# A change to a kernel

A Trainium2 kernel in Tile. Each change is traced through the code before it is run; then its result is given, and at the end why.

## The inputs

From the reference program:

~~~python
D_MODEL = 1024
BATCH = 1
SEQ = 1024
DEPTH = 1
CTX_LEN = 256
GRID_W = 64
W_LRU = 1024
LRU_HEADS = 16
LRU_HEAD_DIM = W_LRU // LRU_HEADS
CONV_W = 4
LRU_C = 8.0
W_FFT = 512
FFT_GROUPS = 4
FFT_GROUP_DIM = W_FFT // FFT_GROUPS
W_POOL = 512
POOL_WINDOWS = (2, 4, 8, 16)
POOL_GROUPS = len(POOL_WINDOWS)
POOL_GROUP_DIM = W_POOL // POOL_GROUPS
N_BRANCH = 3
IN_COLS = 2 * W_LRU + 2 * W_FFT + 2 * W_POOL + N_BRANCH * D_MODEL
SPLIT_POINTS = tuple(int(v) for v in np.cumsum([W_LRU, W_LRU, W_FFT, W_FFT, W_POOL, W_POOL]))
RMS_EPS = 1e-6
POS_BASE = 10000.0
kernel_name = "hybrid_rglru_fourier_pool_dit"
_first_inputs = setup_inputs
_narrow_inputs = setup_inputs
~~~

The reference program's inputs, by name, type and shape:

~~~text
x: float32 [1, 1024, 1024]
c: float32 [1, 1024]
ctx: float32 [1, 256, 1024]
c_ctx: float32 [1024]
norm_g: float32 [1, 1024]
ada_w: float32 [1, 1024, 3072]
ada_b: float32 [1, 3072]
w_in: float32 [1, 1024, 7168]
conv_w: float32 [1, 4, 1024]
conv_b: float32 [1, 1024]
lru_wa: float32 [1, 2, 16, 64, 64]
lru_ba: float32 [1, 2, 1024]
lru_wx: float32 [1, 2, 16, 64, 64]
lru_bx: float32 [1, 2, 1024]
lru_lam: float32 [1, 2, 1024]
fft_w: float32 [1, 4, 128, 128]
pool_w: float32 [1, 4, 128, 128]
pool_scale: float32 [1, 512]
proj_a: float32 [1, 1024, 1024]
proj_b: float32 [1, 512, 1024]
proj_c: float32 [1, 512, 1024]
w_out: float32 [1, 1024, 1024]
final_g: float32 [1024]
~~~

## The kernel

This version passes the check below. Parts that the changes do not touch are left out, as marked.

~~~python
from contextlib import ExitStack
import concourse.bass as bass
import concourse.tile as tile
from concourse import mybir
from concourse._compat import with_exitstack
F32 = mybir.dt.float32
F32R = mybir.dt.float32r
AF = mybir.ActivationFunctionType
ALU = mybir.AluOpType
D = 1024
T = 1024
TC = 256
NK = 8
HALF = 512
EPS = 1e-6
WINS = (2, 4, 8, 16)
O_NG, O_AB, O_CW, O_CB, O_BA, O_BX, O_LAM, O_PS = 0, 8, 32, 64, 72, 88, 104, 120
N_SMALL = 124
B_ULRU, B_ZLRU, B_UF, B_ZF, B_UP, B_ZP, B_G = 0, 8, 16, 20, 24, 28, 32
@with_exitstack
def tile_hybrid_mixer(
    ctx: ExitStack,
# ... lines 23 to 40 left out
    k_edge: bass.AP,
    k_row: bass.AP,
    k_col: bass.AP,
    out: bass.AP,
    dbg=None,
):
    nc = tc.nc
    V, S, G, PE, SP = nc.vector, nc.scalar, nc.gpsimd, nc.tensor, nc.sync
    const = ctx.enter_context(tc.tile_pool(name="const", bufs=1))
    p4 = ctx.enter_context(tc.tile_pool(name="p4", bufs=35))
    praw = ctx.enter_context(tc.tile_pool(name="praw", bufs=3))
    pwt = ctx.enter_context(tc.tile_pool(name="pw", bufs=6))
    p2 = ctx.enter_context(tc.tile_pool(name="p2", bufs=12))
    p1 = ctx.enter_context(tc.tile_pool(name="p1", bufs=3))
    pacc = ctx.enter_context(tc.tile_pool(name="pacc", bufs=4, space=bass.MemoryType.PSUM))
    pd = ctx.enter_context(tc.tile_pool(name="pd", bufs=1, space=bass.MemoryType.DRAM))
    def f4(name, shape=(128, 1024), pool=None):
        return (pool or p4).tile(list(shape), F32, tag="t4", name=name)
    def f2(name, shape=(128, 512)):
        return p2.tile(list(shape), F32, tag="t2", name=name)
    def r4(name, shape=(128, 1024), pool=None):
        return (pool or p4).tile(list(shape), F32R, tag="t4", name=name)
    def r2(name, shape=(128, 512)):
        return p2.tile(list(shape), F32R, tag="t2", name=name)
    def acc(name):
        return pacc.tile([128, 1024], F32, tag="acc", name=name)
    kept = {}
    stores, late = [], 0
    def keep(key, t, part=slice(0, 1024)):
        if key not in kept:
            kept[key] = pd.tile([128, 1024], F32, tag="k_" + key, name="k_" + key)
        stores.append((late, kept[key][:, part], t))
        if not late:
            flush_stores(0)
    def flush_stores(limit):
        while stores and stores[0][0] <= limit:
            _, o, i = stores.pop(0)
            SP.dma_start(out=o, in_=i)
    def taken(key):
        k = kept.pop(key)
        assert all(o.tensor is not k[:, 0:1].tensor for _, o, _ in stores), key
        return k
    def fetch(key, t):
        SP.dma_start(out=t, in_=taken(key))
        return t
    def f(t):
        return t.bitcast(F32)
    def act(o, i, func=AF.Identity, **kw):
        S.activation(out=o, in_=i, func=func, **kw)
    def tt(o, a, b, op):
        V.tensor_tensor(o, a, b, op=op)
    def stt(o, a, s, b, op0, op1, **kw):
        V.scalar_tensor_tensor(o, a, s, b, op0=op0, op1=op1, **kw)
    def dump(name, ap):
        if dbg is not None and name in dbg:
            SP.dma_start(out=dbg[name], in_=ap)
    def split(hi, lo, src, eng="act", low="dve"):
        if eng == "act":
            S.copy(hi, src)
        elif eng == "pool":
            G.tensor_scalar(hi, src, 1.0, 0.0, op0=ALU.mult, op1=ALU.add)
        else:
            V.tensor_copy(hi, src)
        (G if low == "pool" else V).tensor_tensor(lo, src, f(hi), op=ALU.subtract)
    class Weight:
        def __init__(self, name, src, shape=(128, NK, 128), pools=(praw, pwt, pwt)):
            self.name, self.shape, self.pools = name, shape, pools
            self.raw = f4(name + "_f", shape, pools[0])
            SP.dma_start(out=self.raw, in_=src)
        def mk(self):
            self.hi, self.lo = (r4(self.name + n, self.shape, p) for n, p in zip(("_h", "_l"), self.pools[1:]))
            return self.hi
        def low(self, eng):
            eng.tensor_tensor(self.lo, self.raw, f(self.hi), op=ALU.subtract)
            self.raw = None
        def ready(self, eng="act", low="dve"):
            if self.raw is not None:
                self.mk()
                split(self.hi, self.lo, self.raw, eng, low)
                self.raw = None
            return self
    class Queue:
        AHEAD = 2
        def __init__(self, items):
            self.items, self.made, self.pos = items, [], 0
        def load(self, n):
            while len(self.made) < min(n, len(self.items)):
                key, src, shape = self.items[len(self.made)]
                self.made.append((key, Weight(key, src, shape)))
        def start(self):
            self.load(self.AHEAD)
        def get(self, key):
            for k, w in self.made:
                if k == key:
                    return w
            raise KeyError(key)
        def take(self, key, eng="act", ahead=1, low="dve"):
            assert self.items[self.pos][0] == key, (key, self.items[self.pos][0])
            self.load(self.pos + 1 + max(self.AHEAD, ahead))
            w = self.made[self.pos][1].ready(eng, low)
            for n in range(ahead):
                if self.pos + 1 + n < len(self.made):
                    self.made[self.pos + 1 + n][1].ready(eng, low)
            self.made[self.pos] = (key, None)
            self.pos += 1
            return w
    def mm3(o, pairs, first=True, last=True):
        n = len(pairs)
        for i, (wh, wl, xh, xl) in enumerate(pairs):
            PE.matmul(out=o, lhsT=wl, rhs=xh, start=first and i == 0, stop=False)
            PE.matmul(out=o, lhsT=wh, rhs=xl, start=False, stop=False)
            PE.matmul(out=o, lhsT=wh, rhs=xh, start=False, stop=last and i == n - 1)
    sml = const.tile([128, N_SMALL], F32, name="sml")
    pos = const.tile([128, 320], F32, name="pos")
    ones = const.tile([128, 128], F32, name="ones")
    edge = const.tile([128, 26], F32, name="edge")
    eps = const.tile([128, 1], F32, name="eps")
    sc = const.tile([128, 160], F32, name="sc")
    b1 = sc[:, 0:8]
    gsc, shc = ([[const.tile([128, 1], F32, name=f"{n}{v}_{k}") for k in range(NK)] for v in range(2)]
                for n in ("gsc", "shc"))
    gtc = sc[:, 40:48]
    c8 = sc[:, 48:64]
    c4 = sc[:, 64:80]
    tmp = [sc[:, 80 + 16 * i:96 + 16 * i] for i in range(4)]
    rss = sc[:, 144:160]
    ht = {}
    ch = [None] * 2
    cl = [None] * 2
    def hs(k, h):
        return ht[k, h][:, 0:HALF], ht[k, h][:, HALF:T]
    def proj_half(o, w, h, ks=range(NK), **kw):
        mm3(o[:, h * HALF:(h + 1) * HALF],
            [(w.hi[:, k, :], w.lo[:, k, :]) + hs(k, h) for k in ks], **kw)
    def in_block(b):
        return w_in[b]
    KK = (128, NK, 128)
    def item(key):
        for pre, b in (("u", B_ULRU), ("z", B_ZLRU), ("UF", B_UF), ("ZF", B_ZF), ("UP", B_UP), ("ZP", B_ZP),
                       ("g", B_G), ("h", B_G + 8), ("i", B_G + 16)):
            if key[:-1] == pre:
                return key, in_block(b + int(key[-1])), KK
        n = int(key[-1])
        return key, {"pa": pa, "pb": pb, "pc": pc}[key[:-1]][n], KK
    ET = mybir.EngineType
    REST = {ET.DVE, ET.Activation, ET.Pool, ET.SP}
    with tc.manual_schedule(engines={ET.PE}):
        strict = ExitStack()
        strict.enter_context(tc.manual_schedule(engines=REST))
        later = []
        def flush():
            todo = later[:]
            later.clear()
            for t in todo:
                t()
        V.memset(eps, EPS)
        warm = p2.tile([128, 512], F32, tag="t2", name="warm")
        G.memset(warm, 0.5)
        G.memset(ones, 1.0)
        act(rss[:, 0:1], eps, AF.Silu)
        xt = [f4(f"x{k}") for k in range(NK)]
        sb = [f4("sb0"), None]
        ada_t, wt, cx = {}, {}, []
        H = [slice(0, HALF), slice(HALF, T)]
        def load_ada(n):
            ada_t[n] = f4(f"ada{n}")
            SP.dma_start(out=ada_t[n], in_=ada[n])
        FIRST, NEXT, LAST = ("z0", "z1", "z2", "z3"), "z4", ("z5", "z6", "z7")
        chunks = []
        def load_chunk(c):
            chunks.append(Weight(f"wc{c}", w_in[B_ZLRU:B_ZLRU + 4, :, 2 * c:2 * c + 2, :].rearrange("b p k o -> p b k o"),
                                 (128, 4, 2, 128), CHUNK_POOLS[c]))
        CHUNK_POOLS = ((praw, pwt, pwt), (praw, pwt, pwt), (praw, pwt, p4), (p4, p4, p4))
        def load_w(nm):
            wt[nm] = Weight("w" + nm, item(nm)[1], KK, (praw, p4, p4))
        crow = f4("crow", (1, 1024))
        SP.dma_start(out=crow, in_=cc[0:1, :])
        SP.dma_start(out=pos, in_=k_pos)
        for k in range(NK):
            SP.dma_start(out=xt[k], in_=xT[k])
            if k == 0:
                SP.dma_start(out=sml, in_=small)
            load_ada(8 + k)
            if k % 2 == 0:
                load_chunk(k // 2)
        SP.dma_start(out=edge, in_=k_edge)
        def add_pos(k, eng=V):
            v = xt[k].rearrange("p (r c) -> p r c", c=64)
            if k < 4:
                e = pos[:, k * 16:(k + 1) * 16].unsqueeze(2).to_broadcast([128, 16, 64])
            else:
                e = pos[:, 64 + (k - 4) * 64:64 + (k - 3) * 64].unsqueeze(1).to_broadcast([128, 16, 64])
            eng.tensor_tensor(v, v, e, op=ALU.add)
        rstd = f4("rstd")
        junk = p2.tile([128, 1024], mybir.dt.bfloat16, tag="t2", name="junk")
        bz = p1.tile([128, 8], F32, tag="t1", name="bz")
        pre_ps = acc("warm")
        def warm_up(n):
            for _ in range(n):
                PE.matmul(out=pre_ps[:, 0:512], lhsT=warm[:, 0:128], rhs=warm, start=True, stop=True)
        def rstd_part(vs, pss):
            for v, ps in zip(vs, pss):
                act(v, ps, AF.Ln, scale=1.0 / D, bias=eps)
            for v in vs:
                act(v, v, AF.Exp, scale=-0.5)
        def dot(t, v, dst):
            stt(junk, t, 1.0, sb[v], ALU.mult, ALU.mult, accum_out=dst)
        def dot_scale(k, v):
            t = ada_t.pop(8 + k)
            g = gsc[v][k]
            dot(t, v, g)
            stt(g, g, b1[:, k:k + 1], sml[:, O_NG + k:O_NG + k + 1], ALU.add, ALU.mult)
        def dot_shift(k, v):
            s_ = shc[v][k]
            dot(ada_t.pop(k), v, s_)
            tt(s_, s_, sml[:, O_AB + k:O_AB + k + 1], ALU.add)
        xs = {}
        def x_scaled(k):
            g = gsc[0][k]
            for h in range(2):
                t = xs[k, h] = r4(f"xs{k}_{h}")
                if k:
                    act(t[:, 0:HALF], xt[k][:, H[h]], scale=g)
                else:
                    V.tensor_scalar(t[:, 0:HALF], xt[k][:, H[h]], g, 0.0, op0=ALU.mult, op1=ALU.add)
                stt(t[:, HALF:T], xt[k][:, H[h]], g, f(t[:, 0:HALF]), ALU.mult, ALU.subtract)
        def h_hi(k):
            sc_, sh_ = gsc[0][k], shc[0][k]
            act(xt[k], xt[k], bias=sh_, scale=sc_)
            for h in range(2):
                ht[k, h] = r4(f"h{k}_{h}")
                S.copy(hs(k, h)[0], xt[k][:, H[h]])
        def h_lo(k, eng):
            for h in range(2):
                hi, lo = hs(k, h)
                eng.tensor_tensor(lo, xt[k][:, H[h]], f(hi), op=ALU.subtract)
        def wave(k, ws, src):
            for n in range(3):
                for nm, hi, lo in ws:
                    o = pacc_t[nm]
                    for h in range(2):
                        x = src[k, h][:, HALF:T] if n == 2 else src[k, h][:, 0:HALF]
                        PE.matmul(out=bank(o, h), lhsT=lo if n == 1 else hi, rhs=x,
                                  start=k == 0 and n == 0, stop=k == NK - 1 and n == 2)
        def chunk(k, names):
            w = chunks[k // 2]
            return [(nm, w.hi[:, b, k % 2, :], w.lo[:, b, k % 2, :]) for b, nm in enumerate(FIRST) if nm in names]
        def whole(k, names):
            return [(nm, wt[nm].hi[:, k, :], wt[nm].lo[:, k, :]) for nm in names]
        def bank(o, h):
            return o[h] if isinstance(o, list) else o[:, H[h]]
        lam = sml[:, O_LAM:O_LAM + 16]
        t0, t1, t2, t3 = tmp
        def decay_exp():
            V.tensor_scalar(t0, lam, -1.0, 0.0, op0=ALU.mult, op1=ALU.add)
            tt(t1, t0, lam, ALU.min)
            act(t1, t1, AF.Exp)
        def decay():
# ... lines 299 to 304 left out
            for n in (13, 11, 9, 7, 5, 3):
                stt(t3, t3, 1.0 / n, t2, ALU.add, ALU.mult)
            stt(t3, t3, 1.0, t1, ALU.add, ALU.mult)
            stt(t0, t3, 2.0, t0, ALU.mult, ALU.add)
            V.tensor_scalar(c8, t0, -8.0, 0.0, op0=ALU.mult, op1=ALU.add)
            V.tensor_scalar(c4, t0, 4.0, 0.0, op0=ALU.mult, op1=ALU.add)
        warm_up(1)
        for h in range(2):
            PE.matmul(out=pre_ps[:, H[h]], lhsT=ones[0:1, :], rhs=crow[:, H[h]], start=True, stop=True)
        act(sb[0], pre_ps, AF.Silu)
        V.tensor_scalar(b1, sml[:, O_AB + 8:O_AB + 16], 1.0, 0.0, op0=ALU.add, op1=ALU.add)
        crow = None
        warm_up(0)
        sqs, zv = None, {}
        pacc_t = {"z0": acc("z0"), "z1": acc("z1"), "z2": acc("z2"), "z3": acc("z3")}
        def prepare(k):
            add_pos(k, V if k else G)
            dot_scale(k, 0)
        def copy_out(nm):
            zv[nm] = [f2(f"v{nm}_{h}") for h in range(2)]
            o = pacc_t.pop(nm)
            for h in range(2):
                S.copy(zv[nm][h], bank(o, h))
        def scaled_by_norm(nm, eng=V):
            if nm not in zv:
                o = pacc_t.pop(nm)
                t = f4("v" + nm)
                zv[nm] = [t[:, H[h]] for h in range(2)]
                for h in range(2):
                    tt(zv[nm][h], bank(o, h), rstd[:, H[h]], ALU.mult)
                return
            for h in range(2):
                eng.tensor_tensor(zv[nm][h], zv[nm][h], rstd[:, H[h]], op=ALU.mult)
        def norm(k, eng):
            eng.tensor_tensor(xt[k], xt[k], rstd, op=ALU.mult)
        prepare(0)
        for k in range(NK):
            x_scaled(k)
            if k % 2 == 0:
                chunks[k // 2].ready("act", "dve" if k == 0 else "pool")
            sq = f4(f"sq{k}")
            act(sq, xt[k], AF.Square)
            if k == 0:
                sqs = sq
            elif k < NK - 1:
                G.tensor_tensor(sqs, sqs, sq, op=ALU.add)
            if k < NK - 1:
                prepare(k + 1)
                wave(k, chunk(k, FIRST), xs)
            if k == 3:
                load_ada(0)
                load_ada(1)
            if k == 4:
                load_ada(2)
                load_w(NEXT)
            if 3 < k < 7:
                dot_shift(k - 4, 0)
            if k == 5:
                load_ada(3)
            if k == 6:
                load_ada(4)
                wt[NEXT].ready("act", "pool")
        for k in range(3, 6):
            if k > 3:
                load_ada(k + 1)
            dot_shift(k, 0)
        load_w("z5")
        act(rss[:, 0:1], eps, AF.Ln)
        wave(7, chunk(7, "z2"), xs)
        copy_out("z2")
        wave(7, chunk(7, "z0"), xs)
        ps = acc("ss")
        ps = [ps[:, sl] for sl in H]
        for t in (sqs, sq):
            for h in range(2):
                PE.matmul(out=ps[h], lhsT=ones, rhs=t[:, H[h]], start=t is sqs, stop=t is sq)
        copy_out("z0")
        rstd_part([rstd[:, H[0]], rstd[:, H[1]]], ps)
        decay_exp()
        wave(7, chunk(7, "z1"), xs)
        wave(7, chunk(7, "z3"), xs)
        sqs = sq = t = None
        pacc_t[NEXT] = acc(NEXT)
        for k in range(NK):
            wave(k, whole(k, [NEXT]), xs)
            for h in range(2):
                xs.pop((k, h))
        load_ada(7)
        load_w("z6")
        load_w("z7")
        shs = p1.tile([128, NK, 2], F32R, tag="t1", name="shs")
        def shift_parts():
            sh = p1.tile([128, NK], F32, tag="t1", name="sh")
            for k in range(NK):
                V.tensor_copy(sh[:, k:k + 1], shc[0][k])
            V.tensor_copy(shs[:, :, 0], sh)
            tt(shs[:, :, 1], sh, f(shs[:, :, 0]), ALU.subtract)
        def shifted():
            psb = acc("psb")
            for k in range(NK):
                w, r = chunks[k // 2], k % 2
                for n, p in enumerate((w.hi, w.lo)):
                    PE.matmul(out=psb[0:2, 0:HALF], lhsT=shs[:, k, :], rhs=p[:, :, r, :],
                              start=k == 0 and n == 0, stop=k == NK - 1 and n == 1)
            w = wt.pop(NEXT)
            for k in range(NK):
                for n, p in enumerate((w.hi, w.lo)):
                    PE.matmul(out=psb[0:2, HALF:HALF + 128], lhsT=shs[:, k, :], rhs=p[:, k, :],
                              start=k == 0 and n == 0, stop=k == NK - 1 and n == 1)
            chunks.clear()
            return psb
        def shift_columns(psb):
            row = f4("row")
            S.copy(row[0:2, 0:640], psb[0:2, 0:640])
            for b in range(5):
                PE.matmul(out=psb[:, 640 + b:641 + b], lhsT=row[0:2, b * 128:(b + 1) * 128], rhs=ones[0:2, 0:1],
                          start=True, stop=True)
        def first_done(ns):
            for n in ns:
                nm = (FIRST + (NEXT,))[n]
                for h, v in enumerate(zv.pop(nm)):
                    act(v, v, AF.Silu, bias=bz[:, n:n + 1])
                    keep(nm, v, H[h])
        def ZA(j):
            z = f4(f"sz{j}")
            o = pacc_t.pop(f"z{j}")
            if isinstance(o, list):
                for h in range(2):
                    act(z[:, H[h]], o[h], AF.Silu)
            else:
                act(z, o, AF.Silu)
            keep(f"z{j}", z)
        rc = rstd[:, 0:TC]
        def ctx_square():
            sq = f4("sqc")
            act(sq, cx[0].rearrange("p k t -> p (k t)"), AF.Square)
            for n in range(2):
                G.tensor_tensor(sq[:, 0:HALF], sq[:, 0:HALF], sq[:, HALF:T], op=ALU.add)
                act(sq[:, HALF:T], cx[1][:, 2 * n:2 * n + 2, :].rearrange("p k t -> p (k t)"), AF.Square)
            for n in (HALF, TC):
                G.tensor_tensor(sq[:, 0:n], sq[:, 0:n], sq[:, n:2 * n], op=ALU.add)
            return sq
        def ctx_sum(sq):
            psc = acc("ssc")
            PE.matmul(out=psc[:, 0:TC], lhsT=ones, rhs=sq[:, 0:TC], start=True, stop=True)
            return psc
        def load_ctx():
            for i in range(2):
                cx.append(f4(f"cx{i}", (128, 4, TC)))
                SP.dma_start(out=cx[i], in_=cT[i])
        norm(0, V)
        norm(1, V)
        norm(2, G)
        norm(3, G)
        pacc_t["z6"] = acc("z6")
        for k in range(NK):
            h_hi(k)
            if k == 0:
                scaled_by_norm("z1")
                pacc_t["z5"] = acc("z5")
            h_lo(k, V)
            if k < 3:
                if k < 2:
                    dot_shift(k + 6, 0)
                wt[LAST[k]].ready("act", "pool" if k else "dve")
                if k:
                    norm(2 * k + 2, G)
                    norm(2 * k + 3, G)
            if k == 0:
                scaled_by_norm("z4")
                wave(0, whole(0, LAST[:1]), ht)
            elif k == 1:
                scaled_by_norm("z3")
                pacc_t["z7"] = acc("z7")
                wave(1, whole(1, LAST[:1]), ht)
                wave(0, whole(0, LAST[1:2]), ht)
                wave(1, whole(1, LAST[1:2]), ht)
            elif k == 2:
                shift_parts()
                scaled_by_norm("z0", G)
                scaled_by_norm("z2", G)
                wave(2, whole(2, LAST[:2]), ht)
                for n in range(3):
                    wave(n, whole(n, LAST[2:]), ht)
                psb = shifted()
            elif k < 7:
                wave(k, whole(k, LAST), ht)
            else:
                for nm in ("z6", "z7", "z5"):
                    wave(k, whole(k, [nm]), ht)
            if k == 5:
                shift_columns(psb)
        sb[1] = f4("sb1")
        SP.dma_start(out=sb[1], in_=cc[1:2, :].to_broadcast([128, 1024]))
        S.copy(bz[:, 0:5], psb[:, 640:645])
        ZA(6)
        act(sb[1], sb[1], AF.Silu)
        first_done((0, 1, 2))
        ZA(7)
        first_done((3, 4))
        ZA(5)
        strict.close()
        wt.clear()
        def ctx_scale(k):
            v = cx[k // 4][:, k % 4, :]
            stt(v, v, gsc[1][k], rc, ALU.mult, ALU.mult)
            act(v, v, bias=shc[1][k])
        cst, ready = {}, set()
        def ctx_dots(k):
            load_ada(8 + k)
            dot_scale(k, 1)
            ready.add(("d", k))
        def ctx_shifts(k):
            load_ada(k)
            dot_shift(k, 1)
            ready.add(("s", k))
        def ctx_squares():
            cst["sq"] = ctx_square()
        def ctx_norms():
            ps = ctx_sum(cst.pop("sq"))
            rstd_part([rc], [ps[:, 0:TC]])
            ready.add("n")
        def ctx_parts(i):
            assert "n" in ready and all({("d", k), ("s", k)} <= ready for k in range(4 * i, 4 * i + 4))
            ch[i], cl[i] = (r4(f"c{n}{i}", (128, 4, TC)) for n in "hl")
            for k in range(4 * i, 4 * i + 4):
                ctx_scale(k)
            split(ch[i], cl[i], cx[i])
            cx[i] = None
            ready.add(("c", i))
        def decays():
            decay()
            ready.add("a")
        LANES = slice(0, 64), slice(64, 128)
        DIRS = (0, 1)
        def col(v, j, d):
            return v[:, d * 8 + j:d * 8 + j + 1]
        def conv(o, u, n, j):
            act(o, u[:, 0:n], bias=sml[:, O_CB + j:O_CB + j + 1], scale=sml[:, O_CW + 16 + j:O_CW + 17 + j])
            for i in (0, 1, 3):
                cw = sml[:, O_CW + i * 8 + j:O_CW + i * 8 + j + 1]
                if i < 2:
                    stt(o[:, 2 - i:n], u[:, 0:n - 2 + i], cw, o[:, 2 - i:n], ALU.mult, ALU.add)
                else:
                    stt(o[:, 0:n - 1], u[:, 1:n], cw, o[:, 0:n - 1], ALU.mult, ALU.add)
        lrus = {}
        def lru(j):
            t = lrus[j] = {}
            def weights():
                wf = f2(f"bd{j}_f", (128, 4, 128))
                SP.dma_start(out=wf, in_=bdw[j])
                t["wh"], t["wl"] = r2(f"bd{j}_h", (128, 4, 128)), r2(f"bd{j}_l", (128, 4, 128))
                split(t["wh"], t["wl"], wf)
            def taken_in():
                t["c"] = p1.tile([128, TC], F32, tag="t1", name=f"xcc{j}")
                conv(t["c"], t.pop("cps"), TC, j)
                t["x"] = f4(f"xc{j}")
                conv(t["x"], t.pop("ps"), T, j)
            def stack(o, d, x):
                a, b = LANES[x], LANES[1 - x]
                S.copy(o[a], d[a])
                tt(o[b], d[a], f(o)[a], ALU.subtract)
            def parts():
                t["xc"] = r2(f"xs{j}", (128, 2, TC))
                for x in DIRS:
                    stack(t["xc"][:, x, :], t["c"], x)
                for x in DIRS:
                    t["xs", x] = r4(f"xs{j}_{x}")
                    stack(t["xs", x], t["x"], x)
            def both(o, n, x):
                for m, w in enumerate((t["wl"], t["wh"])):
                    PE.matmul(out=o, lhsT=w[:, n, :], rhs=x, start=m == 0, stop=m == 1)
            def bias(x, kind):
                b = (O_BA if kind == "r" else O_BX) + 2 * j + x
                return sml[:, b:b + 1]
            def gates_c():
                o = t["oc"] = acc(f"bdc{j}")
                cs = t.pop("xc")
                for n in range(4):
                    both(o[:, n * TC:(n + 1) * TC], 2 * (n % 2) + n // 2, cs[:, n % 2, :])
            def gate(x, kind):
                o = t["o", x, kind] = acc(f"bd{kind}{j}_{x}")
                for h in range(2):
                    both(o[:, H[h]], 2 * x + (kind == "i"), t["xs", x][:, H[h]])
                if kind == "i":
                    t.pop(("xs", x))
            def sigmoid_c():
                g, o = f4(f"gc{j}"), t.pop("oc")
                t["gc"] = g
                for n in range(4):
                    x, kind = n % 2, "ri"[n // 2]
                    for d in DIRS:
                        act(g[LANES[x], (2 * (n // 2) + d) * TC:(2 * (n // 2) + d + 1) * TC],
                            o[LANES[d], n * TC:(n + 1) * TC], AF.Sigmoid, bias=bias(x, kind)[LANES[d]])
                i = g[:, 2 * TC:].rearrange("p (d t) -> p d t", d=2)
                tt(i, i, t.pop("c").unsqueeze(1).to_broadcast([128, 2, TC]), ALU.mult)
            def sigmoid(x, kind):
                o = t.pop(("o", x, kind))
                for d in DIRS:
                    if not x:
                        t[kind, d] = f4(f"{kind}{j}_{d}")
                    g = t[kind, d]
                    act(g[LANES[x]], o[LANES[d]], AF.Sigmoid, bias=bias(x, kind)[LANES[d]])
                    if kind == "i" and x:
                        tt(g, g, t["x"], ALU.mult)
            def exp(d):
                assert "a" in ready
                a = t["a", d] = f4(f"a{j}_{d}")
                act(a, t["r", d], AF.Exp, scale=col(c8, j, d))
                act(t["r", d], t["r", d], AF.Tanh, scale=col(c4, j, d))
            def exp_c():
                assert "a" in ready
                a, r = f2(f"ac{j}"), t["gc"]
                t["ac"] = a
                for d in DIRS:
                    sl = slice(d * TC, (d + 1) * TC)
                    act(a[:, sl], r[:, sl], AF.Exp, scale=col(c8, j, d))
                    act(r[:, sl], r[:, sl], AF.Tanh, scale=col(c4, j, d))
            def sqrt_c():
                r = t["gc"][:, 0:2 * TC]
                act(r, r, AF.Sqrt)
            def sqrt(d):
                act(t["r", d], t["r", d], AF.Sqrt)
            def scan_c():
                a, r, i = t.pop("ac"), t["gc"][:, 0:2 * TC], t["gc"][:, 2 * TC:]
                stt(r, a, 1.0, r, ALU.add, ALU.mult)
                tt(r, r, i, ALU.mult)
                for d in DIRS:
                    sl = slice(d * TC, (d + 1) * TC)
                    run(i[:, sl], a[:, sl], r[:, sl], 0.0, d)
                t["s"] = i[:, TC - 1:TC], i[:, TC:TC + 1]
            def run(o, a, b, s, d):
                w = slice(None, None, -1 if d else 1)
                V.tensor_tensor_scan(o[:, w], a[:, w], b[:, w], s, op0=ALU.mult, op1=ALU.add)
            def scan(d):
                a, r, i = t.pop(("a", d)), t.pop(("r", d)), t["i", d]
                stt(r, a, 1.0, r, ALU.add, ALU.mult)
                tt(r, r, i, ALU.mult)
                run(i, a, r, t["s"][d], d)
            def z_load():
                t["z"] = fetch(f"z{j}", f4(f"z{j}"))
            def gated():
                z, hf, hb = t.pop("z"), t.pop(("i", 0)), t.pop(("i", 1))
                tt(hf, hf, hb, ALU.add)
                tt(z, z, hf, ALU.mult)
                keep(f"y{j}", z)
                t.clear()
                del lrus[j]
            P = lambda f, *a: lambda: f(*a)
            return dict(w=weights, in_=taken_in, sp=parts, gc=gates_c, sc=sigmoid_c, ec=exp_c, qc=sqrt_c, kc=scan_c,
# ... lines 655 to 657 left out
        def fold(g, u):
# ... lines 659 to 661 left out
            V.tensor_copy(ue[:, 0:513:512], u[:, 0:513:512])
            tt(fo[:, 513:1024], u[:, 1:512], u[:, 1023:512:-1], ALU.subtract)
            tt(u[:, 0:256], ue[:, 0:256], ue[:, 512:256:-1], ALU.add)
            tt(u[:, 256:512], ue[:, 0:256], ue[:, 512:256:-1], ALU.subtract)
            tt(u[:, 513:768], uo[:, 1:256], uo[:, 511:256:-1], ALU.subtract)
            tt(u[:, 769:1024], uo[:, 1:256], uo[:, 511:256:-1], ALU.add)
            V.tensor_copy(u[:, 768:769], uo[:, 256:257])
            V.tensor_copy(u[:, 512:513], ue[:, 256:257])
            keep(f"UF{g}", u)
        def pool(g, u):
# ... lines 672 to 674 left out
            for n in range(g + 1):
                n = 2 ** n
                cur = st[-1]
                nx = st[-2] if len(st) > 2 else f4(f"pd{g}_{n}")
                tt(nx[:, n:T], cur[:, n:T], cur[:, 0:T - n], ALU.add)
                V.tensor_copy(nx[:, 0:n], cur[:, 0:n])
                st.append(nx)
            cur = st[-1]
            sf = p1.tile([128, 16], F32, tag="t1", name=f"sf{g}")
            if hw > 1:
                V.tensor_tensor_scan(sf[:, 0:w][:, ::-1], ones[:, 0:w], u[:, T - w:T][:, ::-1], 0.0,
                                     op0=ALU.mult, op1=ALU.add)
            eo = hw - 1
            q = st[-2] if len(st) > 2 else f4(f"pq{g}")
            tt(q[:, 0:hw], cur[:, hw - 1:w - 1], edge[:, eo:eo + hw], ALU.mult)
            tt(q[:, 0:hw], q[:, 0:hw], u[:, 0:hw], ALU.subtract)
            stt(q[:, hw:T - hw + 1], cur[:, w - 1:T], 1.0 / w, u[:, hw:T - hw + 1], ALU.mult, ALU.subtract)
            if hw > 1:
                ro = 15 + sum(x // 2 - 1 for x in WINS[:g])
                tt(q[:, T - hw + 1:T], sf[:, 1:hw], edge[:, ro:ro + hw - 1], ALU.mult)
                tt(q[:, T - hw + 1:T], q[:, T - hw + 1:T], u[:, T - hw + 1:T], ALU.subtract)
            keep(f"UP{g}", q[:, 0:T])
        open_ = {}
# ... lines 698 to 726 left out
        TW = (774, 1024, 512)
        def load_tabs():
            off = 0
            for n, wd in enumerate(TW):
                lo = f4(f"tf{n}", (128, wd))
                SP.dma_start(out=lo, in_=k_tab[:, off:off + wd])
                tabs[n] = lo
                off += wd
        def split_tabs():
            for n, wd in enumerate(TW):
                raw = tabs[n]
                tabs[n] = (r4(f"th{n}", (128, wd)), r4(f"tl{n}", (128, wd)))
                split(*tabs[n], raw)
        def table(cls, b):
            if cls == 0:
                n, sl = 0, slice(b * 258, (b + 1) * 258)
            elif cls < 3:
                n, sl = 1, slice((cls - 1) * 512 + b * 256, (cls - 1) * 512 + (b + 1) * 256)
            else:
                n, sl = 2, slice(b * 256, (b + 1) * 256)
            assert isinstance(tabs[n], tuple)
            return tabs[n][0][:, sl], tabs[n][1][:, sl]
        pq = {}
        def load_dft():
            pq["cg"] = f4("cg", (128, 256))
            SP.dma_start(out=pq["cg"], in_=k_mat[:, 256:512])
            pq["fw"] = f4("fw", (128, 512))
            SP.dma_start(out=pq["fw"], in_=gw[:, 0, :, :].rearrange("p g o -> p (g o)"))
        def group_dft():
            cg, fw = pq["cg"], pq["fw"]
            pq["h"], pq["l"] = [], []
            ps = acc("pq")
            for n in range(2):
                PE.matmul(out=ps[:, H[n]], lhsT=cg[:, n * 128:(n + 1) * 128], rhs=fw, start=True, stop=True)
                hi, lo = r2(f"pqh{n}"), r2(f"pql{n}")
                split(hi, lo, ps[:, H[n]])
                pq["h"].append(hi)
                pq["l"].append(lo)
        ff = {}
        def load_fold(g):
            w = fetch(f"UF{g}", f4(f"fo{g}"))
            fh, fl = r4(f"fh{g}"), r4(f"fl{g}")
            ex = p1.tile([128, 2, 128], F32R, tag="t1", name=f"ex{g}")
            V.tensor_scalar(ex, ones.unsqueeze(1).to_broadcast([128, 2, 128]), 0.0, 0.0, op0=ALU.mult, op1=ALU.add)
            split(ex[:, 0, 0:1], ex[:, 1, 0:1], w[:, 512:513], "dve")
            V.memset(w[:, 512:513], 0.0)
            split(fh, fl, w)
            ff["f", g] = (fh, fl, ex)
        def S1(g):
# ... lines 776 to 786 left out
            xe = p1.tile([128, 2, 128], F32R, tag="t1", name=f"xe{g}")
# ... lines 788 to 790 left out
        def bsplit(y, name):
            h, l = r4(name + "h"), r4(name + "l")
            split(h, l, y)
            return h, l
# ... lines 795 to 820 left out
        def load_poolw():
            raw = f2("pwf")
            SP.dma_start(out=raw, in_=gw[:, 1, :, :].rearrange("p g o -> p (g o)"))
            pw["h"], pw["l"] = r2("pwh"), r2("pwl")
            split(pw["h"], pw["l"], raw)
        def load_pool(g):
            q = fetch(f"UP{g}", f4(f"pp{g}"))
            ff["p", g] = r4(f"ph{g}"), r4(f"pl{g}")
            split(*ff["p", g], q)
        zs = {}
        def load_z(b, g):
            zs[b, g] = fetch(f"Z{b.upper()}{g}", f4(f"z{b}{g}"))
        def MP(g):
            ph, pl = ff.pop(("p", g))
            o = acc(f"mp{g}")
            sl = slice(g * 128, (g + 1) * 128)
            for h in range(2):
                mm3(o[:, H[h]], [(pw["h"][:, sl], pw["l"][:, sl], ph[:, H[h]], pl[:, H[h]])])
            y = zs.pop(("p", g))
            stt(y, o, sml[:, O_PS + g:O_PS + g + 1], y, ALU.mult, ALU.mult)
            ysc[g] = bsplit(y, f"c{g}")
        macc, gates = {}, {}
        def load_gate(b, d):
            gates[b, d] = fetch("hig"[b] + str(d), f4(f"gt{b}_{d}"))
# ... lines 845 to 866 left out
        def load_y(k):
            y = fetch(f"y{k}", f4(f"yf{k}"))
            yh[k], yl[k] = r4(f"yh{k}"), r4(f"yl{k}")
            split(yh[k], yl[k], y)
        mtot = {}
        def load_m(d):
            mtot[d] = fetch(f"m{d}", f4(f"mt{d}"))
            load_gate(2, d)
        mh, ml = [None] * 8, [None] * 8
        def merge(d, o):
            g, m = gates.pop((2, d)), mtot.pop(d)
            tt(g, g, o, ALU.mult)
            tt(m, m, g, ALU.add)
            mh[d], ml[d] = r4(f"mh{d}"), r4(f"ml{d}")
            split(mh[d], ml[d], m)
        woh, wol = [None] * 8, [None] * 8
        wof = {}
        def load_wo(k):
            wof[k] = Weight(f"wo{k}", wo[k], (128, 1024), (praw,) + ((pwt, pwt) if k < 3 else (p4, p4)))
        def split_wo(k):
            w = wof.pop(k).ready()
            woh[k], wol[k] = w.hi, w.lo
        diag, gt = {}, {}
        def load_ident():
            diag["i"] = p1.tile([128, 128], F32, tag="t1", name="ident")
            SP.dma_start(out=diag["i"], in_=k_mat[:, 128:256])
        def gate_rows():
            assert gate["n"] == 8
            ps = acc("gt")
            gt["b"] = f4("gtb")
            for h in range(2):
                dg = f2(f"dg{h}", (128, 4, 128))
                tt(dg, diag["i"].unsqueeze(1).to_broadcast([128, 4, 128]),
                   gtc[:, 4 * h:4 * h + 4].unsqueeze(2).to_broadcast([128, 4, 128]), ALU.mult)
                PE.matmul(out=ps[:, H[h]], lhsT=ones, rhs=dg.rearrange("p d c -> p (d c)"), start=True, stop=True)
            S.copy(gt["b"], ps)
        def load_sbg():
            gate["s"] = f4("sbg")
            SP.dma_start(out=gate["s"], in_=cc[0:1, :].to_broadcast([128, 1024]))
            act(gate["s"], gate["s"], AF.Silu)
        gate = dict(n=0)
        def gate_step(d):
            t = f4(f"adg{d}")
            SP.dma_start(out=t, in_=ada[16 + d])
            stt(t, t, 1.0, gate["s"], ALU.mult, ALU.mult, accum_out=gtc[:, d:d + 1])
            tt(gtc[:, d:d + 1], gtc[:, d:d + 1], sml[:, O_AB + 16 + d:O_AB + 17 + d], ALU.add)
            gate["n"] += 1
            if d == 7:
                del gate["s"]
        def halves(*keys):
            return [(k, h) for k in keys for h in range(2)]
# ... lines 918 to 920 left out
        LRU_AT = {}
# ... lines 922 to 938 left out
        def on(u, func, *a, table=ev):
            u = pos_of[u] if not isinstance(u, int) else u
            table.setdefault(u, []).append(lambda: func(*a))
# ... lines 942 to 950 left out
        AT = (("w", 0), ("in_", 1), ("sp", 1), ("gc", 4), ("g0r", 4), ("sc", 4), ("g0i", 5), ("s0r", 5), ("g1r", 6),
# ... lines 952 to 1005 left out
        strict.enter_context(tc.manual_schedule(engines=REST))
# ... lines 1007 to 1011 left out
        def load_res(i):
            xp[i] = f4(f"xr{i}", pool=praw)
            er = f2(f"er{i}")
            SP.dma_start(out=xp[i], in_=xn[i * 128:(i + 1) * 128, :])
            for r in range(2):
                SP.dma_start(out=er[r * 64:(r + 1) * 64, :],
                             in_=k_row[2 * i + r:2 * i + r + 1, :].to_broadcast([64, 512]))
            G.tensor_tensor(xp[i][:, 0:512], xp[i][:, 0:512], er, op=ALU.add)
            G.tensor_tensor(xp[i][:, 512:1024], xp[i][:, 512:1024], colt, op=ALU.add)
# ... lines 1021 to 1023 left out
        def WO(i, ks, first, last):
            if first:
                po[i] = acc(f"o{i}")
            for h in range(2):
                sl = slice(h * HALF, (h + 1) * HALF)
                mm3(po[i][:, sl], [(mh[k][:, i * 128:(i + 1) * 128], ml[k][:, i * 128:(i + 1) * 128],
                                    woh[k][:, sl], wol[k][:, sl]) for k in ks], first=first, last=last)
# ... lines 1031 to 1047 left out
        CUTS = ((0, 512), (512, 768), (768, 1024))
# ... lines 1049 to 1092 left out
    def emb(n):
        ang = np.arange(n, dtype=f32)[:, None] * omega[None, :]
        return np.concatenate([np.sin(ang), np.cos(ang)], axis=-1).astype(f32)
# ... lines 1096 to 1149 left out
_NAMES = ["xT", "cT", "cc", "ada", "w_in", "bdw", "gw", "pa", "pb", "pc", "wo", "small", "fg", "xn", "k_pos", "k_mat",
          "k_tab", "k_edge", "k_row", "k_col"]
def kernel(**inputs):
# ... lines 1153 to 1156 left out
    for name, a in zip(_NAMES, _layout(inputs)):
        arrays[f"in_{name}"] = a
        args.append(nc.dram_tensor(f"in_{name}", a.shape, mybir.dt.from_np(a.dtype), kind="ExternalInput").ap())
    args.append(nc.dram_tensor("out", (T, D), F32, kind="ExternalOutput").ap())
# ... lines 1161 to 1165 left out
~~~

## The check

Each version is built for the chip and then run in the instruction-level simulator with its race detector on. The run must end, and the outputs must be finite and agree with the reference within bounds. A version can fail by a data race, a semaphore race, a deadlock, NaN or inf, wrong values, a read of memory that it has not written, or a refusal by the build. The simulator fills memory that was never written with NaN and refuses most reads of bytes that still belong to an earlier tile. Tile gives a tile its slot at its first write; tiles of one tag take their slots in the order in which the code first writes them, while other ready work may be reordered; a deadlock over slots is found when the kernel is built.

## Change 1, to the kernel above

~~~diff
--- before.py
+++ after.py
@@ -47,10 +47,10 @@
     nc = tc.nc
     V, S, G, PE, SP = nc.vector, nc.scalar, nc.gpsimd, nc.tensor, nc.sync
     const = ctx.enter_context(tc.tile_pool(name="const", bufs=1))
-    p4 = ctx.enter_context(tc.tile_pool(name="p4", bufs=35))
+    p4 = ctx.enter_context(tc.tile_pool(name="p4", bufs=36))
     praw = ctx.enter_context(tc.tile_pool(name="praw", bufs=3))
     pwt = ctx.enter_context(tc.tile_pool(name="pw", bufs=6))
-    p2 = ctx.enter_context(tc.tile_pool(name="p2", bufs=12))
+    p2 = ctx.enter_context(tc.tile_pool(name="p2", bufs=10))
     p1 = ctx.enter_context(tc.tile_pool(name="p1", bufs=3))
     pacc = ctx.enter_context(tc.tile_pool(name="pacc", bufs=4, space=bass.MemoryType.PSUM))
     pd = ctx.enter_context(tc.tile_pool(name="pd", bufs=1, space=bass.MemoryType.DRAM))
@@ -168,7 +168,7 @@
     ch = [None] * 2
     cl = [None] * 2
     def hs(k, h):
-        return ht[k, h][:, 0:HALF], ht[k, h][:, HALF:T]
+        return tuple(t[:, h * HALF:(h + 1) * HALF] for t in ht[k])
     def proj_half(o, w, h, ks=range(NK), **kw):
         mm3(o[:, h * HALF:(h + 1) * HALF],
             [(w.hi[:, k, :], w.lo[:, k, :]) + hs(k, h) for k in ks], **kw)
@@ -205,12 +205,12 @@
         def load_ada(n):
             ada_t[n] = f4(f"ada{n}")
             SP.dma_start(out=ada_t[n], in_=ada[n])
-        FIRST, NEXT, LAST = ("z0", "z1", "z2", "z3"), "z4", ("z5", "z6", "z7")
+        FIRST, NEXT, LAST = ("z0", "z1", "z2", "z3"), ("z4", "z5"), ("z6", "z7")
         chunks = []
         def load_chunk(c):
             chunks.append(Weight(f"wc{c}", w_in[B_ZLRU:B_ZLRU + 4, :, 2 * c:2 * c + 2, :].rearrange("b p k o -> p b k o"),
                                  (128, 4, 2, 128), CHUNK_POOLS[c]))
-        CHUNK_POOLS = ((praw, pwt, pwt), (praw, pwt, pwt), (praw, pwt, p4), (p4, p4, p4))
+        CHUNK_POOLS = ((praw, pwt, pwt),) * 3 + ((praw, p4, p4),)
         def load_w(nm):
             wt[nm] = Weight("w" + nm, item(nm)[1], KK, (praw, p4, p4))
         crow = f4("crow", (1, 1024))
@@ -221,7 +221,7 @@
             if k == 0:
                 SP.dma_start(out=sml, in_=small)
             load_ada(8 + k)
-            if k % 2 == 0:
+            if k in (0, 2, 4):
                 load_chunk(k // 2)
         SP.dma_start(out=edge, in_=k_edge)
         def add_pos(k, eng=V):
@@ -255,31 +255,24 @@
             dot(ada_t.pop(k), v, s_)
             tt(s_, s_, sml[:, O_AB + k:O_AB + k + 1], ALU.add)
         xs = {}
-        def x_scaled(k):
-            g = gsc[0][k]
-            for h in range(2):
-                t = xs[k, h] = r4(f"xs{k}_{h}")
-                if k:
-                    act(t[:, 0:HALF], xt[k][:, H[h]], scale=g)
-                else:
-                    V.tensor_scalar(t[:, 0:HALF], xt[k][:, H[h]], g, 0.0, op0=ALU.mult, op1=ALU.add)
-                stt(t[:, HALF:T], xt[k][:, H[h]], g, f(t[:, 0:HALF]), ALU.mult, ALU.subtract)
-        def h_hi(k):
-            sc_, sh_ = gsc[0][k], shc[0][k]
-            act(xt[k], xt[k], bias=sh_, scale=sc_)
-            for h in range(2):
-                ht[k, h] = r4(f"h{k}_{h}")
-                S.copy(hs(k, h)[0], xt[k][:, H[h]])
-        def h_lo(k, eng):
-            for h in range(2):
-                hi, lo = hs(k, h)
-                eng.tensor_tensor(lo, xt[k][:, H[h]], f(hi), op=ALU.subtract)
+        def xs_hi(k):
+            xs[k] = r4(f"xh{k}"), r4(f"xl{k}")
+            act(xs[k][0], xt[k], scale=gsc[0][k])
+        def xs_lo(k):
+            stt(xs[k][1], xt[k], gsc[0][k], f(xs[k][0]), ALU.mult, ALU.subtract)
+        def h_scaled(k):
+            stt(xt[k], xt[k], gsc[0][k], rstd, ALU.mult, ALU.mult)
+            ht[k] = r4(f"hh{k}"), r4(f"hl{k}")
+            act(ht[k][0], xt[k], bias=shc[0][k])
+        def h_lo(k):
+            stt(ht[k][1], xt[k], shc[0][k], f(ht[k][0]), ALU.add, ALU.subtract)
+            xt[k] = None
         def wave(k, ws, src):
             for n in range(3):
                 for nm, hi, lo in ws:
                     o = pacc_t[nm]
                     for h in range(2):
-                        x = src[k, h][:, HALF:T] if n == 2 else src[k, h][:, 0:HALF]
+                        x = src[k][n == 2][:, H[h]]
                         PE.matmul(out=bank(o, h), lhsT=lo if n == 1 else hi, rhs=x,
                                   start=k == 0 and n == 0, stop=k == NK - 1 and n == 2)
         def chunk(k, names):
@@ -317,9 +310,6 @@
         warm_up(0)
         sqs, zv = None, {}
         pacc_t = {"z0": acc("z0"), "z1": acc("z1"), "z2": acc("z2"), "z3": acc("z3")}
-        def prepare(k):
-            add_pos(k, V if k else G)
-            dot_scale(k, 0)
         def copy_out(nm):
             zv[nm] = [f2(f"v{nm}_{h}") for h in range(2)]
             o = pacc_t.pop(nm)
@@ -335,63 +325,69 @@
                 return
             for h in range(2):
                 eng.tensor_tensor(zv[nm][h], zv[nm][h], rstd[:, H[h]], op=ALU.mult)
-        def norm(k, eng):
-            eng.tensor_tensor(xt[k], xt[k], rstd, op=ALU.mult)
-        prepare(0)
+        sq = {}
+        def squares_add(k):
+            if k:
+                tt(sq[0], sq[0], sq[k], ALU.add)
+                del sq[k]
+        add_pos(0)
         for k in range(NK):
-            x_scaled(k)
-            if k % 2 == 0:
-                chunks[k // 2].ready("act", "dve" if k == 0 else "pool")
-            sq = f4(f"sq{k}")
-            act(sq, xt[k], AF.Square)
+            dot_scale(k, 0)
             if k == 0:
-                sqs = sq
-            elif k < NK - 1:
-                G.tensor_tensor(sqs, sqs, sq, op=ALU.add)
+                chunks[0].ready()
+            xs_hi(k)
+            sq[k] = f4(f"sq{k}")
+            act(sq[k], xt[k], AF.Square)
             if k < NK - 1:
-                prepare(k + 1)
+                add_pos(k + 1)
+            if k:
+                squares_add(k - 1)
+            xs_lo(k)
+            if k % 2 and k < NK - 1:
+                chunks[k // 2 + 1].ready()
+            if k == 0:
+                load_chunk(3)
+            if k == 3:
+                load_w("z4")
+            if k == 4:
+                load_w("z5")
+            if 1 < k < 6:
+                load_ada(k - 2)
+            if k < NK - 1:
                 wave(k, chunk(k, FIRST), xs)
-            if k == 3:
-                load_ada(0)
-                load_ada(1)
-            if k == 4:
-                load_ada(2)
-                load_w(NEXT)
-            if 3 < k < 7:
-                dot_shift(k - 4, 0)
-            if k == 5:
-                load_ada(3)
-            if k == 6:
-                load_ada(4)
-                wt[NEXT].ready("act", "pool")
-        for k in range(3, 6):
-            if k > 3:
-                load_ada(k + 1)
-            dot_shift(k, 0)
-        load_w("z5")
         act(rss[:, 0:1], eps, AF.Ln)
-        wave(7, chunk(7, "z2"), xs)
+        wt["z4"].ready()
+        wave(7, chunk(7, ["z2"]), xs)
         copy_out("z2")
-        wave(7, chunk(7, "z0"), xs)
+        wave(7, chunk(7, ["z0"]), xs)
         ps = acc("ss")
         ps = [ps[:, sl] for sl in H]
-        for t in (sqs, sq):
+        for n, t in enumerate((sq[0], sq[7])):
             for h in range(2):
-                PE.matmul(out=ps[h], lhsT=ones, rhs=t[:, H[h]], start=t is sqs, stop=t is sq)
+                PE.matmul(out=ps[h], lhsT=ones, rhs=t[:, H[h]], start=n == 0, stop=n == 1)
+        sq.clear()
         copy_out("z0")
+        wave(7, chunk(7, ["z1"]), xs)
         rstd_part([rstd[:, H[0]], rstd[:, H[1]]], ps)
-        decay_exp()
-        wave(7, chunk(7, "z1"), xs)
-        wave(7, chunk(7, "z3"), xs)
-        sqs = sq = t = None
-        pacc_t[NEXT] = acc(NEXT)
-        for k in range(NK):
-            wave(k, whole(k, [NEXT]), xs)
-            for h in range(2):
-                xs.pop((k, h))
+        copy_out("z1")
+        wave(7, chunk(7, ["z3"]), xs)
+        dot_shift(0, 0)
+        load_ada(4)
+        dot_shift(1, 0)
+        load_ada(5)
+        wt["z5"].ready()
+        dot_shift(2, 0)
+        load_ada(6)
+        dot_shift(3, 0)
         load_ada(7)
         load_w("z6")
         load_w("z7")
+        decay_exp()
+        for nm in NEXT:
+            pacc_t[nm] = acc(nm)
+        for k in range(NK):
+            wave(k, whole(k, NEXT), xs)
+            del xs[k]
         shs = p1.tile([128, NK, 2], F32R, tag="t1", name="shs")
         def shift_parts():
             sh = p1.tile([128, NK], F32, tag="t1", name="sh")
@@ -406,22 +402,24 @@
                 for n, p in enumerate((w.hi, w.lo)):
                     PE.matmul(out=psb[0:2, 0:HALF], lhsT=shs[:, k, :], rhs=p[:, :, r, :],
                               start=k == 0 and n == 0, stop=k == NK - 1 and n == 1)
-            w = wt.pop(NEXT)
-            for k in range(NK):
-                for n, p in enumerate((w.hi, w.lo)):
-                    PE.matmul(out=psb[0:2, HALF:HALF + 128], lhsT=shs[:, k, :], rhs=p[:, k, :],
-                              start=k == 0 and n == 0, stop=k == NK - 1 and n == 1)
+            for b, nm in enumerate(NEXT):
+                w = wt.pop(nm)
+                o = psb[0:2, HALF + b * 128:HALF + (b + 1) * 128]
+                for k in range(NK):
+                    for n, p in enumerate((w.hi, w.lo)):
+                        PE.matmul(out=o, lhsT=shs[:, k, :], rhs=p[:, k, :],
+                                  start=k == 0 and n == 0, stop=k == NK - 1 and n == 1)
             chunks.clear()
             return psb
         def shift_columns(psb):
             row = f4("row")
-            S.copy(row[0:2, 0:640], psb[0:2, 0:640])
-            for b in range(5):
-                PE.matmul(out=psb[:, 640 + b:641 + b], lhsT=row[0:2, b * 128:(b + 1) * 128], rhs=ones[0:2, 0:1],
+            S.copy(row[0:2, 0:768], psb[0:2, 0:768])
+            for b in range(6):
+                PE.matmul(out=psb[:, 768 + b:769 + b], lhsT=row[0:2, b * 128:(b + 1) * 128], rhs=ones[0:2, 0:1],
                           start=True, stop=True)
         def first_done(ns):
             for n in ns:
-                nm = (FIRST + (NEXT,))[n]
+                nm = (FIRST + NEXT)[n]
                 for h, v in enumerate(zv.pop(nm)):
                     act(v, v, AF.Silu, bias=bz[:, n:n + 1])
                     keep(nm, v, H[h])
@@ -439,10 +437,10 @@
             sq = f4("sqc")
             act(sq, cx[0].rearrange("p k t -> p (k t)"), AF.Square)
             for n in range(2):
-                G.tensor_tensor(sq[:, 0:HALF], sq[:, 0:HALF], sq[:, HALF:T], op=ALU.add)
+                tt(sq[:, 0:HALF], sq[:, 0:HALF], sq[:, HALF:T], ALU.add)
                 act(sq[:, HALF:T], cx[1][:, 2 * n:2 * n + 2, :].rearrange("p k t -> p (k t)"), AF.Square)
             for n in (HALF, TC):
-                G.tensor_tensor(sq[:, 0:n], sq[:, 0:n], sq[:, n:2 * n], op=ALU.add)
+                tt(sq[:, 0:n], sq[:, 0:n], sq[:, n:2 * n], ALU.add)
             return sq
         def ctx_sum(sq):
             psc = acc("ssc")
@@ -452,57 +450,42 @@
             for i in range(2):
                 cx.append(f4(f"cx{i}", (128, 4, TC)))
                 SP.dma_start(out=cx[i], in_=cT[i])
-        norm(0, V)
-        norm(1, V)
-        norm(2, G)
-        norm(3, G)
-        pacc_t["z6"] = acc("z6")
+        scaled_by_norm("z3")
+        for nm in LAST:
+            pacc_t[nm] = acc(nm)
         for k in range(NK):
-            h_hi(k)
-            if k == 0:
-                scaled_by_norm("z1")
-                pacc_t["z5"] = acc("z5")
-            h_lo(k, V)
-            if k < 3:
-                if k < 2:
-                    dot_shift(k + 6, 0)
-                wt[LAST[k]].ready("act", "pool" if k else "dve")
-                if k:
-                    norm(2 * k + 2, G)
-                    norm(2 * k + 3, G)
-            if k == 0:
-                scaled_by_norm("z4")
-                wave(0, whole(0, LAST[:1]), ht)
-            elif k == 1:
-                scaled_by_norm("z3")
-                pacc_t["z7"] = acc("z7")
-                wave(1, whole(1, LAST[:1]), ht)
-                wave(0, whole(0, LAST[1:2]), ht)
-                wave(1, whole(1, LAST[1:2]), ht)
-            elif k == 2:
+            h_scaled(k)
+            if k + 4 < NK:
+                dot_shift(k + 4, 0)
+            if k:
+                h_lo(k - 1)
+            if k in (1, 3):
+                wt[LAST[k // 2]].ready()
+            if k == 4:
                 shift_parts()
-                scaled_by_norm("z0", G)
-                scaled_by_norm("z2", G)
-                wave(2, whole(2, LAST[:2]), ht)
-                for n in range(3):
-                    wave(n, whole(n, LAST[2:]), ht)
-                psb = shifted()
-            elif k < 7:
+        h_lo(NK - 1)
+        for nm in NEXT:
+            scaled_by_norm(nm)
+        for k in range(NK):
+            if k < NK - 1:
                 wave(k, whole(k, LAST), ht)
             else:
-                for nm in ("z6", "z7", "z5"):
+                for nm in LAST:
                     wave(k, whole(k, [nm]), ht)
+            if k == 3:
+                psb = shifted()
             if k == 5:
                 shift_columns(psb)
+        for nm in ("z0", "z1", "z2"):
+            scaled_by_norm(nm)
         sb[1] = f4("sb1")
         SP.dma_start(out=sb[1], in_=cc[1:2, :].to_broadcast([128, 1024]))
-        S.copy(bz[:, 0:5], psb[:, 640:645])
+        S.copy(bz[:, 0:6], psb[:, 768:774])
+        act(sb[1], sb[1], AF.Silu)
         ZA(6)
-        act(sb[1], sb[1], AF.Silu)
+        ZA(7)
+        first_done((3, 4, 5))
         first_done((0, 1, 2))
-        ZA(7)
-        first_done((3, 4))
-        ZA(5)
         strict.close()
         wt.clear()
         def ctx_scale(k):
~~~

### Trace

1. The diff in order.
 - Pools: `p4` goes from 35 to 36 slots, `p2` from 12 to 10.
 - `hs` reads a pair `ht[k]` instead of `ht[k, h]`.
 - `NEXT` becomes `("z4","z5")`, `LAST` becomes `("z6","z7")`. Chunk pools: chunks 0-2 in `praw/pwt/pwt`, chunk 3 in `praw/p4/p4`, loaded at k=0.
 - `xs_hi/xs_lo`, `h_scaled/h_lo` replace `x_scaled/h_hi/h_lo`; tiles are now hi and lo of 1024 columns. `wave` indexes `src[k][n == 2]`.
 - `prepare`, `norm` and most Pool work are removed; squares move to a dict `sq`, with their sums on VectorE.
 - The tail of the first part copies out z2, z0, z1 to `p2`; z4 and z5 run in one wave loop.
 - `shifted`/`shift_columns` cover six blocks; bias columns move to 768..773.
 - The h loop, the z6/z7 waves, `bz[:, 0:6]` and the `first_done` order change.

2. Space. A t4 slot is 4096 bytes per partition. A t2 slot is 512 × 4 = 2048 (`junk` is 1024 bf16, also 2048). The change is +4096 − 2 × 2048 = 0 bytes, so SBUF use is unchanged.

3. When does a slot free? If it needed the Python name to die, the leftover loop variable `t` would pin `sq7`. In the old version `xt`, `sb[0]`, `rstd`, 16 h tiles, six z5-z7 weights and vz1, vz3, vz4 were all still named after wave 7: 8+1+1+16+6+3 = 35, and `sb1` would need a 36th of 35. That version builds, so release follows the last access and `t` is harmless.

4. `p4` in the k loop. After the loads: xt 8, ada8-15 8, sb0 1 = 17 (crow is dead after its matmul). k=0: ada8 goes, xh0, xl0, sq0 come: 19. k=1: 21. k=2: 21−1+3−1 (sq1), plus ada0 = 23. k=5: chunk 3 hi/lo and ada3 bring 31. k=6: 32, briefly 33. k=7: −ada15, xh7, sq7, −sq6, xl7 = 33: xt 8, sb0, xs 16, sq0, sq7, ada0-3, chunk 3 two. `wt["z4"].ready()` makes 35 and `rstd` 36, exactly full. Nothing waits there.

5. The next tight point. After the ss matmuls sq0 and sq7 free: 34. `dot_shift(0, 0)`/ada4 and `dot_shift(1, 0)`/ada5 keep 34; z5 hi/lo make 36; shifts 2 and 3 trade for ada6 and ada7: 36. Then `scaled_by_norm("z3")` wants `vz3`, the 37th. Can xs0 free without it? `wave(0, whole(0, NEXT), xs)` needs z4, z5 weights and two accumulators; the weights are already placed, and z5's low half precedes vz3 on VectorE. So xs0 frees and vz3 follows. No cycle.

6. PSUM slots, four of `acc`. z0-z3 fill them (z3 waits for the `sb[0]` read of `pre_ps`). TensorE runs z2, z0, ss, z1, z3; ss takes z2's slot after `copy_out("z2")`, which precedes on ScalarE. z4 takes z0's after its copy, and z5 takes ss's after the Ln reads. z6 takes z1's after its copy, z7 takes z3's after `vz3`. `psb` at k=3 takes z4's after `scaled_by_norm("z4")`, which VectorE reaches after h work that asks nothing of the later TensorE waves. Closed.

7. `praw`, three slots: wc0, wc1, wc2. wc3 waits for `chunks[0].ready()` at k=0; z4 for wc1 (k=1), z5 for wc2 (k=3), z6 for wc3 (k=5), z7 for z4's split. Each precedes. The SP queue blocked on wc3 has every xt and ada8-15 ahead of it. `pwt` holds 3 × 2 = 6.

8. h loop slots. With xs gone: xt 8, sb0, chunk 3 two, z4 two, z5 two, rstd, ada4-7, vz3 = 21. Each k adds hh, then hl frees an xt; z6 and z7 add four. At the end: 16+2+2+2+2+2+1+1 = 28. vz4, vz5, row, sb1, sz6, sz7 reach at most 34. Within 36.

9. Values of the split. `src[k][n == 2]` gives the hi tile for n=0 and 1, lo for n=2: w_hi·x_hi, w_lo·x_hi, w_hi·x_lo. Start comes once per half, and each half is a bank of 512 fp32. h: `xt*gsc*rstd`, then hh = that + shift, hl = that + shift − hh. xt is read for xs before h overwrites xt in place; Tile orders the write after the reads. `hs` returns a tuple, so the `+` in `proj_half` holds.

10. Squares: at k, `squares_add(k-1)` adds sq1..sq6 into sq0 by k=7, and sq7 joins by the second matmul. All eight are counted once.

11. Is every shift written before `shift_parts` at k=4? `dot_shift(0..3)` precede the loop and `k + 4 < NK` covers 4..7 at k=0..3. `h_scaled(4)` also has its shift by then. Yes.

12. psb bank 1: z4's group in 512:640 ends before z5's first matmul into 640:768. The Trainium skill (PSUM) says a `first_mm` clears written-bits over the bank and leaves data. The finished z4 sums stay. `row` copies 0:768 on ScalarE before the column matmuls that need it, and columns 768..773 are inside 1024. All six are written before `S.copy(bz[:, 0:6], psb[:, 768:774])`.

13. Names. `(FIRST + NEXT)[5]` is z5, so bias column 5 is block 640:768 of row. z5 is kept by `first_done`, z6 and z7 by `ZA`; no key is lost. zv holds z0-z2 in `p2` and z3-z5 in `p4`.

14. Operands. `tensor_tensor` for vz3-vz5 has one PSUM input and one SBUF. `stt` scalars are `[128, 1]` tiles. Nothing new is given to GpSimd.

15. `p2` at 10. First part: warm, junk, six v tiles = 8. LRU: `bd_f`, `bd_h`, `bd_l`, `xs{j}`, `ac{j}`, about five per head, fewer at once; pq keeps four, pwh/pwl two. Head overlap depends on the event table, which is left out, so this total cannot be formed. No printed line shows more than 10 live.

16. Weighing. Riskiest new access: `vz3`, the 37th t4 tile, closed by `wave(k, whole(k, NEXT), xs)` depending only on earlier tiles. The remaining doubt is a slot cycle in `p2` later on. The forecast is a pass, with deadlock as the main alternative.

Verdict before the run: it passes the check (chance of passing: 72 in 100).

### Result

The version passed the check. It also gave the right result on a Trainium2 chip.

## Why change 1 passed

A near version deadlocked:

~~~text
DeadlockException: Deadlock detected!
Tile wc3_f_165 (needed by I-166, InstDMACopy from kernel.py::109) is waiting for a slot of tag 't4' of pool 'praw' (bufs=3); all of that tag's slots are held by wc0_f_141, wc1_f_149, wc2_f_157.
If the tiles on a line above must be live at the same time, raise bufs= for their tag or give some of them another tag.
  line 1142, in kernel: with tile.TileContext(nc, schedule_with_timeline_sim=True) as tc:
~~~

From that version to this one:

~~~diff
--- before.py
+++ after.py
@@ -222,5 +222,5 @@
                 SP.dma_start(out=sml, in_=small)
             load_ada(8 + k)
-            if k % 2 == 0:
+            if k in (0, 2, 4):
                 load_chunk(k // 2)
         SP.dma_start(out=edge, in_=k_edge)
@@ -346,4 +346,6 @@
             if k % 2 and k < NK - 1:
                 chunks[k // 2 + 1].ready()
+            if k == 0:
+                load_chunk(3)
             if k == 3:
                 load_w("z4")
~~~

The place most likely to break was the SP queue's fourth `praw` tile. `praw` has 3 slots, held by wc0, wc1 and wc2, and only `chunks[0].ready()` frees wc0. The passing version keeps `if k in (0, 2, 4):` in the load loop and issues `load_chunk(3)` at `if k == 0:`, after `chunks[0].ready()` and after the loads of every `xt`, of ada8-15 and of `edge`.

The near version used `if k % 2 == 0:`, so wc3's DMA stood at k=6, ahead of `xt[7]`, ada15 and `edge`. Its message says wc3_f waits for a `t4` slot of `praw` held by wc0_f, wc1_f and wc2_f. It does not print the rest of the ring. Likely it is this: `sb[0]` is a `t4` tile of `p4` whose first write, `act(sb[0], pre_ps, AF.Silu)`, comes in the code after those of `xt[7]` and ada15, and tiles of one tag get slots in that order. Those two loads sit behind wc3 on SP, while the split of wc0 sits behind that Silu on ScalarE and behind `dot_scale(0, 0)`, which reads `sb[0]`, on VectorE. So wc0 could not be freed.

The order rule comes from the stated check; the slot wait comes from the message.

The trace in hindsight. The forecast was right. Step 7 decided it: "The SP queue blocked on wc3 has every xt and ada8-15 ahead of it" is exactly what the near version lacked, though the step did not spell out the ring through `sb[0]`.

Step 4 is false in "briefly 33" at k=6: 31 − ada14 + xh6 + sq6 − sq5 + xl6 peaks at 32, because `squares_add` precedes `xs_lo` on VectorE. The k=7 total of 33 recounts correctly. The 36 at `rstd` in step 4 does not: the Ln that first writes `rstd` waits for a matmul on sq7, which follows both matmuls on sq0, so sq0 is dead by then and at most 35 tiles are live. The 36 of step 5, after z5's two halves, does recount.

Step 15 rested on the left-out event table; the pass settles the doubt about `p2` at 10 slots, and the wait of `vz3` in step 5. Step 3's release rule was inferred from the old version building.

To carry over. When a load into a full pool moves within an in-order DMA queue, check that the instruction freeing its slot needs nothing queued behind that load, including tiles of another pool's tag whose first writes must come in code order.
